# A change to a kernel

A Trainium2 kernel in raw Bass. Each change is traced through the code before it is run; then its result is given, and at the end why.

## The inputs

From the reference program:

~~~python
D_MODEL = 1024
BATCH = 1
SEQ = 512
DEPTH = 1
HGRN_HEADS = 4
HGRN_DK = 128
HGRN_DV = 128
HGRN_WIDTH = HGRN_HEADS * HGRN_DV
HGRN_CHUNK = 64
ATT_HEADS = 8
ATT_DH = 64
ATT_WIDTH = ATT_HEADS * ATT_DH
IDX_HEADS = 8
IDX_DIM = 64
TOPK_MAX = 256
Q_BLOCK = 128
N_BUCKETS = 32
MAX_DISTANCE = 128
MIX_WIDTH = HGRN_WIDTH + ATT_WIDTH
FFN_HIDDEN = -(-8 * D_MODEL // (3 * 256)) * 256
EPS = 1e-6
PROJ_SIZES = (HGRN_HEADS * HGRN_DK,
              HGRN_HEADS * HGRN_DK,
              HGRN_WIDTH,
              HGRN_WIDTH,
              ATT_WIDTH,
              ATT_WIDTH,
              ATT_WIDTH,
              IDX_HEADS * IDX_DIM,
              IDX_DIM,
              IDX_HEADS)
PROJ_TOTAL = sum(PROJ_SIZES)
PROJ_SPLITS = tuple(int(v) for v in np.cumsum(PROJ_SIZES)[:-1])
kernel_name = "hymba_hgrn2_dsa_sandwich_block"
_drawn_inputs = setup_inputs
def setup_inputs(seed: int = 0) -> dict:
    key = jax.random.key(seed)
    ks = jax.random.split(key, 14)
    f32 = jnp.float32
    n = lambda k, shape, s: jax.random.normal(k, shape, f32) * s
    return {
        "x": n(ks[0], (BATCH, SEQ, D_MODEL), 1.0),
        "w_in": n(ks[1], (DEPTH, D_MODEL, PROJ_TOTAL), D_MODEL ** -0.5),
        "lb_logits": n(ks[2], (DEPTH + 1, HGRN_HEADS * HGRN_DK), 0.5),
        "hgrn_gnorm": 1.0 + n(ks[3], (DEPTH, HGRN_DV), 0.1),
        "rel_bias": n(ks[4], (N_BUCKETS, ATT_HEADS), 0.5),
        "w_o": n(ks[5], (DEPTH, MIX_WIDTH, D_MODEL), MIX_WIDTH ** -0.5),
        "norm_pre_mix": 1.0 + n(ks[6], (DEPTH, D_MODEL), 0.1),
        "norm_post_mix": 1.0 + n(ks[7], (DEPTH, D_MODEL), 0.1),
        "norm_pre_ffn": 1.0 + n(ks[8], (DEPTH, D_MODEL), 0.1),
        "norm_post_ffn": 1.0 + n(ks[9], (DEPTH, D_MODEL), 0.1),
        "w_gate": n(ks[10], (DEPTH, D_MODEL, FFN_HIDDEN), D_MODEL ** -0.5),
        "w_up": n(ks[11], (DEPTH, D_MODEL, FFN_HIDDEN), D_MODEL ** -0.5),
        "w_down": n(ks[12], (DEPTH, FFN_HIDDEN, D_MODEL), FFN_HIDDEN ** -0.5),
    }
def setup_inputs(seed=0):
    import zlib
    import numpy as np
    out = dict(_drawn_inputs(seed))
    spreads = {}
    factors = {}
    for name, (base, spread) in spreads.items():
        noise = np.random.default_rng([zlib.crc32(name.encode()), seed]).standard_normal(out[name].shape)
        drawn = base * np.exp(spread * noise) if base else spread * noise
        out[name] = __import__('jax').numpy.asarray(drawn.astype(out[name].dtype))
    for name, factor in factors.items():
        out[name] = (out[name] * factor).astype(out[name].dtype)
    return out
~~~

## The kernel

This version passes the check below. Parts that the changes do not touch are left out, as marked.

~~~python
from contextlib import ExitStack
import numpy as np
import concourse.bass as bass
from concourse import mybir
P = 128
F32 = mybir.dt.float32
F32R = mybir.dt.float32r
U32 = mybir.dt.uint32
ALU = mybir.AluOpType
ACT = mybir.ActivationFunctionType
HEADS_A, DK = 4, 128
HEADS_B, DH = 8, 64
# ... lines 13 to 25 left out
def hymba_layer(nc, x, w_in, lb_logits, hgrn_gnorm, rel_bias, w_o, norm_pre_mix, norm_post_mix,
                norm_pre_ffn, norm_post_ffn, w_gate, w_up, w_down, onehot, out):
    _, S, D = x.shape
    F = w_gate.shape[2]
    TB = S // P
    KT = D // P
    FT = F // P
    W = HEADS_A * DK
    TOP = min(TOPK_MAX, S // 4)
    assert (S, D, W, TB, KT, FT, TOP) == (512, 1024, 512, 4, 8, 22, 128)
# ... lines 36 to 44 left out
    SEG = {"f": W, "q": 0, "i": 2 * W, "g": 3 * W, "aq": 4 * W, "ak": 5 * W, "av": 6 * W, "iq": 7 * W}
# ... lines 46 to 50 left out
    for c in range(FT // 2):
        chunks += [("gate", c), ("up", c)]
    J_DN = len(chunks)
    chunks += [("down", c) for c in range(FT // 2)]
# ... lines 55 to 84 left out
    NB = 9
    STEPS = [("one", c) for c in range(NB)] + [("all", NB)] + [("two", c) for c in range(NB)]
    STEPS += [("all", c) for c in range(NB + 1, FT // 2)]
    ND = len(STEPS)
    MID = NB
    with ExitStack() as ctx:
        def sb(name, shape, dt=F32):
            return ctx.enter_context(nc.sbuf_tensor(name, shape, dt))
        def sem(name):
            return ctx.enter_context(nc.semaphore(name))
        PS = ctx.enter_context(nc.psum_tensor("PS", [P, 8, 512], F32))
        with ExitStack() as low:
            hT_f = low.enter_context(nc.sbuf_tensor("hT_f", [P, 2 * KT * S], F32))
        hT_hi = sb("hT_hi", [P, KT, S], F32R)
        hT_lo = sb("hT_lo", [P, KT, S], F32R)
        with ExitStack() as low:
            W_f = low.enter_context(nc.sbuf_tensor("W_f", [P, 6, CH], F32))
        with ExitStack() as low:
            W_r = low.enter_context(nc.sbuf_tensor("W_r", [P, 6, CH], F32R))
        raw = sb("raw", [P, 2, CH])
        w_hi = sb("w_hi", [P, 2, CH], F32R)
        w_lo = sb("w_lo", [P, 2, CH], F32R)
        N1, N2 = FT * 2 * S, 7936
        low = ExitStack()
        A1 = low.enter_context(nc.sbuf_tensor("A1", [P, N1], F32))
        low.close()
        with ExitStack() as low:
            low.enter_context(nc.sbuf_tensor("A1_front", [P, 6144], F32))
            QK = low.enter_context(nc.sbuf_tensor("QK", [P, 3, HEADS_B, S], F32R))
        with ExitStack() as low:
            low.enter_context(nc.sbuf_tensor("A1_most", [P, 18432], F32))
            w_x = low.enter_context(nc.sbuf_tensor("w_x", [P, 2, CH], F32R))
        ff_lo = sb("ff_lo", [P, FT, S], F32R)
        s_w = sb("s_w", [P, 2 * S_HI], F32R)
        s_t = sb("s_t", [P, 4, 1024], F32R)
        with ExitStack() as low:
            A2_r = low.enter_context(nc.sbuf_tensor("A2_r", [P, N2], F32R))
        A2 = sb("A2", [P, N2])
        with ExitStack() as low:
            ah0 = low.enter_context(nc.sbuf_tensor("ah0", [P, 1024], F32R))
        ident = sb("ident", [P, P])
        lmask = sb("lmask", [P, len(LEVELS), 2, 64])
        mirror = sb("mirror", [P, P])
        M0 = sb("M0", [P, P])
        iw = sb("iw", [P, TB, HEADS_B])
        ss = sb("ss", [P, 40])
        ms = sb("ms", [P, 40])
        rstd = sb("rstd", [P, 40])
        mhalf = sb("mhalf", [P, 16])
        lbt = sb("lbt", [P, 2, HEADS_A])
        lbw = sb("lbw", [P, 6, HEADS_A])
        gn = sb("gn", [P, 1])
        eB = sb("eB", [P, HEADS_A, TB])
        top8 = sb("top8", [P, 8])
        far = sb("far", [P, HEADS_B])
        nm = sb("nm", [P, UNITS])
        sm = sb("sm", [P, UNITS])
        al0 = sb("al0", [P, 512], F32R)
        rs = sb("rs", [P, UNITS])
        def a1(o, n):
            return A1[:, o:o + n]
        QS, QX, KS = QK[:, 0], QK[:, 1], QK[:, 2]
        gT, ya, av = a1(0, 2048), a1(2048, 2048), a1(4096, 2048)
        ROW = 96
        gain_row, gain_in_last, pick_last, iwT = A1[ROW:ROW + 1, 4096:5120], A1[0:ROW + 1, 4096:5120], A1[0:ROW + 1, 6144:6144 + P], a1(5120, 512)
        V = a1(6144, 2048)
        Z = [a1(8192, 2048), a1(10240, 2048)]
        A = a1(19456, 2048)
        Vn = a1(21504, 1024).rearrange("p (m n) -> p m n", m=2)
        Sd = a1(12288, 2048).rearrange("p (c n) -> p c n", c=TB)
        Kn = a1(14336, 1536).rearrange("p (c n) -> p c n", c=TB - 1)
        St = a1(15872, 1536).rearrange("p (c n) -> p c n", c=TB - 1)
        xin = a1(18432, 4096).rearrange("p (t d) -> p t d", t=TB)
        rl = [a1(18432, 512), a1(18944, 512), a1(3072, 512)]
        DOT_BANK = (4, 5, 7)
        BM = [a1(18432, 512), a1(18944, 512), a1(3072, 512)]
        QK_BANK = (7, 1, 0)
# ... lines 162 to 165 left out
        qT, kT = A2[:, 0:2048], A2[:, 2048:4096]
        x2 = A2[:, 0:4096].rearrange("p (t d) -> p t d", t=TB)
        bT = A2[:, 4096:6144]
# ... lines 169 to 174 left out
        oh_sb, tab, g_sb = A2[0:N_BUCKETS, 4096:4736], A2[0:N_BUCKETS, 4736:4744], A2[0:HEADS_B, 4768:5408]
        gain_mid = A2[:, 4096:6144].rearrange("p (a d) -> p a d", a=2)
        sig = [A2[:, 4096:4608], A2[:, 4608:5120]]
        mixed, shared = A2[:, 5120:5632], A2[:, 5632:5888]
        fraw = [a1(f * S, S) for f in range(FT)]
        xsum = a1(4096, 2048).rearrange("p (k t) -> p k t", k=KT)
        SC = {1: A2[:, 6144:6400], 2: A2[:, 6400:6784], 3: A2[:, 6784:7296]}
        gain_out = A2[:, 6144:7168]
        raw_ikw = A2[:, 7296:7296 + KT * IKW]
        Bh = A2[:, 0:4096].rearrange("p (h c) -> p h c", h=HEADS_B)
        T_HI = {1: s_t[:, 0, :], 2: s_t[:, 1, :], 3: w_lo[:, 1, 0:1024], 4: A2_r[:, 5888:6912]}
        T_LO = {1: s_t[:, 2, :], 2: s_t[:, 3, :], 3: w_lo[:, 1, 1024:2048], 4: A2_r[:, 6912:7936]}
        T_RAW = {1: a1(20480, 1024), 2: a1(21504, 1024), 3: a1(2048, 1024), 4: A2[:, 6912:7936]}
# ... lines 188 to 213 left out
        s_dve = sem("dve_chain")
# ... lines 215 to 279 left out
        s_si = sem("gate_silu")
        s_fr = sem("ff_raw_ready")
# ... lines 282 to 300 left out
        s_row = sem("ff_row_sums_ready")
# ... lines 302 to 352 left out
        def raw_src(j):
# ... lines 354 to 362 left out
            lo = c * 256 + SEG.get(kind, 0)
            return src[:, lo:lo + 256].rearrange("(k p) n -> p k n", p=P)
# ... lines 365 to 374 left out
            else:
                eng.wait_ge(s_raw[ring_of(j) % 2], 16 * (ring_of(j) // 2 + 1))
        W_SLOT = {J_FF - 1: 2, J_FF: 0, J_FF + 1: 1, J_FF + 2: 3, J_FF + 3: 0}
        def w_slot(j):
            return W_SLOT.get(j, j % 2)
        def slot_free(eng, j):
            before = [i for i in range(j) if w_slot(i) == w_slot(j)]
            if before:
                used(eng, before[-1])
            elif w_slot(j) >= 2:
                eng.wait_ge(s_pv, UNITS)
        def w_split(j):
            if w_slot(j) == 2:
                return view(w_x[:, 0, :], j), view(w_x[:, 1, :], j)
            if w_slot(j) == 3:
                return view(s_w[:, 0:CH], j), view(s_w[:, CH:2 * CH], j)
            return view(w_hi[:, w_slot(j), :], j), view(w_lo[:, w_slot(j), :], j)
        def ring3(n):
            return W_f[:, RING[n % 3], :]
        def ring3_lo(n):
            return W_r[:, RING[n % 3], :]
        WL = (0, 3, 2, 4)
        def step_raw(d):
            return W_f[:, WL[d % 4], :]
        def step_lo(d):
            return W_r[:, WL[d % 4], :]
        def step_hi(d):
            return (s_w[:, 0:CH], W_r[:, 1, :], s_t[:, 0:2, :].rearrange("p i n -> p (i n)"))[d % 3]
        def rows_hi(d):
            return (ah0[:, :], W_r[:, 5, 0:1024], s_t[:, 2, :])[d % 3]
        def rows_lo(d):
            return (al0[:, :], W_r[:, 5, 1024:1536], s_t[:, 3, 0:512])[d % 3]
        def pair_raw(c):
            return a1(2 * c * S, 2 * S).rearrange("p (b n) -> p b n", b=4)
        def pair_lo(c):
            return ff_lo[:, 2 * c:2 * c + 2, :].rearrange("p f n -> p (f n)")
        def row_sums_of(t, c):
            return t[:, 512 * c:512 * (c + 1)]
        def kept(c):
            if c < 4:
                rows = hT_f[:, 4096 * (c // 2) + 1024 * (c % 2):4096 * (c // 2) + 1024 * (c % 2 + 1)]
                return rows.rearrange("p (k n) -> p k n", k=2)[:, :, S // 2:S]
            return a1(11264 + S_HI + 512 * (c - 4), 512).rearrange("p (k n) -> p k n", k=2)
        def pieces(t):
            return t.rearrange("p (k n) -> p k n", n=256)
        def down_landed(eng, d):
            eng.wait_ge(s_dw[d % 4], sum(32 if STEPS[e][0] == "one" else 16 for e in range(d % 4, d + 1, 4)))
        def steps_done(eng, n):
            if n == NB:
                eng.wait_ge(s_acc, 4)
            else:
                eng.wait_ge(s_step, n - (n > NB))
        def sums_before(d):
            return sum(STEPS[e][0] != "all" for e in range(d + 1))
        def block_raw(n):
            return ring3(n).rearrange("p (k c) -> p k c", k=KT)
        def block_lo(n):
            return ring3_lo(n).rearrange("p (k c) -> p k c", k=KT)
        def block_hi(n):
            return s_w[:, n % 2 * S_HI:n % 2 * S_HI + CH].rearrange("p (k c) -> p k c", k=KT)
        def sums_raw(n):
            return W_f[:, SUMS[n % 2], 0:1536].rearrange("p (i k c) -> p i k c", i=3, k=4)
        def sums_lo_of(n):
            return W_r[:, SUMS[n % 2], 0:1536].rearrange("p (i k c) -> p i k c", i=3, k=4)
        def sums_hi(n):
            return s_w[:, n % 2 * S_HI + CH:(n % 2 + 1) * S_HI].rearrange("p (i k c) -> p i k c", i=3, k=4)
        def raw3_landed(eng, n):
            eng.wait_ge(s_raw3[n % 3], 16 * (n // 3 + 1))
        def results_of(n):
            y, z, f = S_BANKS[n % 2]
            return PS[:, y:z + 1, 0:256], PS[:, f, :].rearrange("p (t n) -> p t n", t=2)
        def halves(t):
            return t.rearrange("p (t n) -> p t n", t=2)
        def view(t, j):
# ... lines 449 to 466 left out
        ctx.enter_context(nc.allow_non_contiguous_dma(reason="lower bounds and group gains go one per partition"))
        block = ctx.enter_context(nc.Block())
# ... lines 469 to 519 left out
        def _(pool):
# ... lines 521 to 538 left out
            pool.tensor_tensor(w_split(0)[1][:, 0:4, :], raw_view(0)[:, 0:4, :], w_split(0)[0][:, 0:4, :].bitcast(F32),
                               ALU.subtract).then_inc(s_lo_half, 1)
# ... lines 541 to 596 left out
            for u in range(UNITS):
# ... lines 598 to 606 left out
                pool.tensor_tensor(BM[u % 3][:, 0:n], M, Bh[:, h, (TB - 1 - b) * P:S], ALU.subtract).then_inc(s_bm, 1)
# ... lines 608 to 616 left out
            pool.dma_start(x2_d, A2[:, 0:TB * D]).then_inc(s_x2s, 16)
# ... lines 618 to 620 left out
            steps_done(pool, NB)
            pool.dma_start(A2[:, 0:TB * D], x2_d).then_inc(s_x2r, 16)
# ... lines 623 to 626 left out
        def _(act):
# ... lines 628 to 820 left out
            def gate_sigmoid(f, bank):
                act.wait_ge(s_gu, 2 * (f // 2) * 2 + (f % 2) + 1)
                if f >= 2:
                    act.wait_ge(s_fr, f - 1)
# ... lines 825 to 832 left out
                act.wait_ge(s_sum, 2 * n + 2)
                act.activation(block_hi(n)[:, :, P:2 * P], block_raw(n)[:, :, P:2 * P], ACT.Copy).then_inc(s_wh[2], 1)
            def pass_on(n, step):
                y, z, f = S_BANKS[n % 2]
                to, of, scale = ((PS[:, f, 256:512], PS[:, y, 0:256], -1.0), (PS[:, f, 0:256], PS[:, f, 256:512], 1.0),
                                 (PS[:, z, 0:256], PS[:, f, 256:512], -1.0))[step]
                act.wait_ge(s_prod, 3 * n + step + 1)
                act.activation(to, of, ACT.Copy, scale=scale).then_inc(s_seed, 1)
            def columns_of_step_hi(d):
                kind, c = STEPS[d]
                if kind == "all":
                    down_landed(act, d)
                else:
                    act.wait_ge(s_dsum, sums_before(d))
                if kind == "one":
                    if c == 4:
                        act.wait_ge(s_gu2, 2 * NS)
                    act.activation(kept(c), pieces(step_raw(d)[:, 1536:2048]), ACT.Copy)
                if d < 2:
                    act.wait_ge(s_gu2, 2 * (NS - 1))
                elif d == 2:
                    act.wait_ge(s_prod, 3 * NS)
                else:
                    steps_done(act, d - 2)
                n = 1536 if kind == "two" else CH
                act.activation(step_hi(d)[:, 0:n], step_raw(d)[:, 0:n], ACT.Copy).then_inc(s_dhi, 1)
            def rows_of_step_hi(d):
                kind, c = STEPS[d]
                if d == 1:
                    act.wait_ge(s_p7, NS)
                elif d == 2:
                    act.wait_ge(s_prod, 3 * NS)
                elif d >= 3:
                    steps_done(act, d - 2)
                if kind == "one":
                    act.wait_ge(s_row, c + 1)
                    act.activation(rows_hi(d)[:, 0:512], row_sums_of(A2, c), ACT.Copy)
                    act.activation(rows_hi(d)[:, 512:1024], a1(2 * c * S, S), ACT.Copy).then_inc(s_fhi, 1)
                elif kind == "two":
                    act.wait_ge(s_dsum, sums_before(d))
                    act.activation(rows_hi(d)[:, 0:768], a1(2 * c * S + 256, 768), ACT.Copy).then_inc(s_fhi, 1)
                else:
                    act.wait_ge(s_fr, 2 * c + 2)
                    act.activation(rows_hi(d), a1(2 * c * S, 2 * S), ACT.Copy).then_inc(s_fhi, 1)
            split(J_FF + 2)
            gate_sigmoid(0, 0)
            gate_sigmoid(1, 1)
            split(J_FF + 3)
            act.wait_ge(s_t4, 3)
            act.activation(s_t[:, 0:2, :], a1(20480, 2048).rearrange("p (i n) -> p i n", i=2), ACT.Copy).then_inc(s_thi, 1)
            act.activation(T_HI[4], T_RAW[4], ACT.Copy).then_inc(s_thi, 1)
            act.wait_ge(s_gu, 4)
            act.activation(T_HI[3], T_RAW[3], ACT.Copy).then_inc(s_thi, 1)
            gate_sigmoid(2, S_BANKS[0][1])
            gate_sigmoid(3, S_BANKS[0][2])
            first_hi(0)
            sums_to_hi(0)
            last_hi(0)
            for n in range(NS):
                if n:
                    pass_on(n - 1, 2)
                if n + 1 < NS:
                    first_hi(n + 1)
                else:
                    rows_of_step_hi(0)
                if n == 0:
                    act.wait_ge(s_si, 4)
                if n == 1:
                    act.wait_ge(s_fr, 4)
                pass_on(n, 0)
                if n + 1 < NS:
                    sums_to_hi(n + 1)
                else:
                    columns_of_step_hi(0)
                if n % 2:
                    act.wait_ge(s_cut, n)
                    act.wait_ge(s_gu2, 2 * n)
                    if n > 1:
                        act.wait_ge(s_fr, n + 3)
                    act.activation(halves(sig[0]), results_of(n - 1)[0], ACT.Sigmoid).then_inc(s_fs, 1)
                    act.activation(sig[1], mixed, ACT.Sigmoid).then_inc(s_fs, 1)
                pass_on(n, 1)
                if n + 1 < NS:
                    if n:
                        act.wait_ge(s_gu2, 2 * n)
                    last_hi(n + 1)
                act.wait_ge(s_p7, n + 1)
                if n:
                    act.wait_ge(s_cut, n)
                act.activation(shared, PS[:, S_BANKS[n % 2][0], 256:512], ACT.Copy).then_inc(s_p7s, 1)
            columns_of_step_hi(1)
            pass_on(NS - 1, 2)
            rows_of_step_hi(1)
            for d in range(2, ND):
                if d <= MID:
                    rows_of_step_hi(d)
                    columns_of_step_hi(d)
                else:
                    columns_of_step_hi(d)
                    rows_of_step_hi(d)
                if d == MID + 1:
                    act.wait_ge(s_acc, 1)
                    for t in range(2):
                        act.activation(first_sum[:, 512 * t:512 * (t + 1)], PS[:, 2 * t, :], ACT.Copy).then_inc(s_u, 1)
                    for t in range(2):
                        act.wait_ge(s_join, 3 + t)
# ... lines 939 to 954 left out
        def _(dve):
# ... lines 956 to 960 left out
            def split(j):
                dve.wait_ge(s_hi, j + 1)
                hi, lo = w_split(j)
                dve.tensor_tensor(lo, raw_view(j), hi.bitcast(F32), ALU.subtract).then_inc(s_lo, 1)
            def turn_lo(n, banks, t):
                dve.wait_ge(s_hhi, n + 1)
                dve.tensor_tensor(hT_lo[:, :, t * P:(t + 1) * P],
                                  PS[:, banks:banks + 2, :].rearrange("p a (k t) -> p (a k) t", t=P),
                                  hT_hi[:, :, t * P:(t + 1) * P].bitcast(F32), ALU.subtract).then_inc(s_hlo, 1)
# ... lines 970 to 976 left out
            def split_first_rest_lo():
                dve.wait_ge(s_hi, 1)
                hi, lo = w_split(0)
                dve.tensor_tensor(lo[:, 4:8, :], raw_view(0)[:, 4:8, :], hi[:, 4:8, :].bitcast(F32),
                                  ALU.subtract).then_inc(s_lo, 1)
# ... lines 982 to 998 left out
            for r in range(2):
                o = dve.tensor_tensor(lbt[:, r, :], lbt[:, r, :], lbw[:, 0, :], ALU.subtract)
# ... lines 1001 to 1042 left out
            def later_states():
                dve.wait_ge(s_T, len(LEVELS))
                dve.wait_ge(s_st0, 1)
                for c in range(1, TB - 1):
                    dve.wait_ge(s_kv, c + 1)
                    for h in range(HEADS_A):
                        own = slice(h * P, (h + 1) * P)
                        o = dve.scalar_tensor_tensor(out=St[:, c, own], in0=St[:, c - 1, own], scalar=eB[:, h, c:c + 1],
                                                     in1=PS[:, 4 + c, own], op0=ALU.mult, op1=ALU.add)
                    o.then_inc(s_st, 1)
                    dve.wait_ge(s_st, c)
            def diagonal():
                dve.wait_ge(s_const, 3)
                for c in range(TB):
                    dve.wait_ge(s_lvl, c + 1)
                    own = (ident, mirror)[c % 2]
                    dve.copy_predicated(Sd[:, c, :].rearrange("p (h t) -> p h t", t=P),
                                        own[:, :].bitcast(U32).unsqueeze(1).to_broadcast([P, HEADS_A, P]),
# ... lines 1061 to 1069 left out
            def stack_lo(g, heads=(0, 1)):
# ... lines 1071 to 1075 left out
                for e in heads[:1] if kind == "ikw" else heads:
                    dve.wait_ge(s_sth, before + (2 if kind == "ikw" else e + 1))
                    p, i = ps[e * DH:(e + 1) * DH, :], 0 if kind == "ikw" else 2 * h + e
                    if kind in ("iq", "aq"):
                        hi = (QX[DH:P, i, :] if e else QS[0:DH, i, :]).bitcast(F32)
                        outs = (QS[DH:P, i, :], QX[0:DH, i, :])
                    else:
                        hi, outs = KS[0:DH, i, :].bitcast(F32), (KS[DH:P, i, :],)
                    for t in outs[:1] if kind == "aq" else outs:
                        o = dve.scalar_tensor_tensor(out=t, in0=p, scalar=scale, in1=hi, op0=ALU.mult,
                                                     op1=ALU.subtract)
# ... lines 1087 to 1118 left out
            def y_lo_a(h):
                dve.wait_ge(s_yha, h + 1)
                dve.tensor_tensor(hT_lo[:, h, :], hb(gT, h), hT_hi[:, h, :].bitcast(F32), ALU.subtract).then_inc(s_yla, 1)
            def y_lo_b(b):
                dve.wait_ge(s_yhi, b + 1)
                dve.tensor_tensor(hT_lo[:, 4:8, b * P:(b + 1) * P],
                                  PS[:, 6, :].rearrange("p (k t) -> p k t", t=P),
                                  hT_hi[:, 4:8, b * P:(b + 1) * P].bitcast(F32), ALU.subtract).then_inc(s_ylo, 1)
# ... lines 1127 to 1234 left out
                dve.scalar_tensor_tensor(out=x2[:, k, :], in0=scr[k], scalar=rstd[:, 4 + k:5 + k],
                                         in1=x2[:, k, :], op0=ALU.mult, op1=ALU.add).then_inc(s_x2, 1)
            def norm_x2(k):
                dve.wait_ge(s_rs, norm("ffn", k))
                dve.wait_ge(s_x2, k + 1)
                dve.scalar_tensor_tensor(out=scr[k], in0=x2[:, k, :], scalar=rstd[:, 8 + k:9 + k],
                                         in1=gain_mid[:, 1, :], op0=ALU.mult, op1=ALU.mult).then_inc(s_hx, 1)
            add_mix(0)
            norm_x2(0)
            add_mix(1)
            norm_x2(1)
            add_mix(2)
            turn_lo(TB, 0, 0)
            turn_lo(TB + 1, 2, 1)
            norm_x2(2)
            add_mix(3)
            split(J_FF + 1)
            norm_x2(3)
            turn_lo(TB + 2, 4, 2)
            dve.wait_ge(s_hlo, TB + 2)
            dve.tensor_tensor(xsum, hT_hi[:, :, 0:S // 2].bitcast(F32), hT_lo[:, :, 0:S // 2].bitcast(F32),
                              ALU.add).then_inc(s_xs, 1)
            turn_lo(TB + 3, 6, 3)
            def silu(f, bank):
                dve.wait_ge(s_fs, f + 1)
                dve.tensor_tensor(sig[f % 2], PS[:, bank, :], sig[f % 2], ALU.mult).then_inc(s_si, 1)
                dve.wait_ge(s_si, f + 1)
            def ff_mul(f, bank):
                dve.wait_ge(s_gu, 4 * (f // 2) + 2 + f % 2 + 1)
                dve.tensor_tensor(fraw[f], PS[:, bank, :], sig[f % 2], ALU.mult).then_inc(s_fr, 1)
            def tiles_of(t):
                return t.rearrange("p (k t n) -> p t k n", k=4, t=2)
            def late_rows(a):
                return PS[:, 4 + a:8:2, :].rearrange("p t (k n) -> p t k n", n=P)
            def early(a):
                return xsum[:, 4 * a:4 * a + 4, :].rearrange("p k (t n) -> p t k n", t=2)
            def row_sums():
                r1, r2, r4 = [tiles_of(T_RAW[i]) for i in (1, 2, 4)]
                dve.wait_ge(s_xs, 1)
                link(dve.tensor_tensor(r1, late_rows(0), early(0), ALU.subtract))
                dve.tensor_tensor(r2, late_rows(1), r1, ALU.subtract).then_inc(s_t4, 1)
                dve.wait_ge(s_t4, 1)
                dve.tensor_tensor(r4, early(1), r2, ALU.subtract).then_inc(s_t4, 1)
                dve.tensor_tensor(tiles_of(T_RAW[3]), r2, early(0), ALU.subtract).then_inc(s_t4, 1)
            def row_sums_lo(n, lo, of, hi):
                dve.wait_ge(s_thi, n + 1)
                dve.tensor_tensor(lo, of, hi.bitcast(F32), ALU.subtract).then_inc(s_tlo, 1)
            def block_sums(n):
                raw3_landed(dve, n)
                if n >= 2:
                    dve.wait_ge(s_prod, 3 * (n - 1))
                else:
                    dve.wait_ge(s_gu, 4 * n + 4)
                w = block_raw(n)
                corner = bass.AP(tensor=w.tensor, offset=w.offset, ap=[w.ap[0], [4 * 256 + P, 2], [256, 4], [1, P]])
                own = sums_raw(n)
                link(dve.tensor_tensor(own[:, 0:2], corner, w[:, 0:4, P:2 * P].unsqueeze(1).to_broadcast([P, 2, 4, P]),
                                       ALU.add))
                dve.tensor_tensor(own[:, 2], own[:, 1], w[:, 0:4, 0:P], ALU.add).then_inc(s_sum, 1)
                dve.wait_ge(s_sum, 2 * n + 1)
                dve.tensor_tensor(w[:, 0:4, P:2 * P], own[:, 2], w[:, 4:8, 0:P], ALU.add).then_inc(s_sum, 1)
            def columns_lo(n, i):
                dve.wait_ge(s_wh[2 if i else 0], n + 1)
                if i == 0:
                    dve.wait_ge(s_sum, 2 * n + 2)
                c = slice(i * P, (i + 1) * P)
                dve.tensor_tensor(block_lo(n)[:, :, c], block_raw(n)[:, :, c], block_hi(n)[:, :, c].bitcast(F32),
                                  ALU.subtract).then_inc(s_wl[2 if i else 0], 1)
            def sums_lo(n):
                dve.wait_ge(s_wh[1], n + 1)
                dve.tensor_tensor(sums_lo_of(n), sums_raw(n), sums_hi(n).bitcast(F32), ALU.subtract).then_inc(s_wl[1], 1)
            def cut(n):
                dve.wait_ge(s_gu2, 2 * n + 1)
                dve.wait_ge(s_p7s, n + 1)
                if n and n % 2 == 0:
                    dve.wait_ge(s_fr, n + 4)
                dve.tensor_tensor(halves(mixed), results_of(n)[1], shared.unsqueeze(1).to_broadcast([P, 2, 256]),
                                  ALU.subtract).then_inc(s_cut, 1)
                dve.wait_ge(s_cut, n + 1)
            def take(n):
                first = results_of(n)[0]
                if n % 2 == 0:
                    dve.wait_ge(s_fs, n + 5)
                    link(dve.tensor_tensor(halves(sig[0]), first, halves(sig[0]), ALU.mult))
                    dve.wait_ge(s_fs, n + 6)
                    dve.tensor_tensor(sig[1], mixed, sig[1], ALU.mult).then_inc(s_free, 1)
                    dve.wait_ge(s_free, n // 2 + 1)
                else:
                    dve.wait_ge(s_gu2, 2 * n + 2)
                    dve.tensor_tensor(halves(fraw[n + 3]), first, halves(sig[0]), ALU.mult).then_inc(s_fr, 1)
                    dve.tensor_tensor(fraw[n + 4], mixed, sig[1], ALU.mult).then_inc(s_fr, 1)
            def ff_row_sums(c):
                if c == 0:
                    dve.wait_ge(s_x2s, 16)
                dve.wait_ge(s_fr, FT if c == NB - 1 else 2 * c + 2)
                p = pair_raw(c)
                own = pieces(row_sums_of(A2, c))
                link(dve.tensor_tensor(own, p[:, 0:2][:, ::-1], p[:, 1:4:2][:, ::-1], ALU.subtract))
                dve.tensor_tensor(p[:, 1], own[:, 0], p[:, 0], ALU.subtract).then_inc(s_row, 1)
            def step_sums(d):
                kind, c = STEPS[d]
                down_landed(dve, d)
                q = step_raw(d).rearrange("p (q n) -> p q n", q=4)
                if kind == "one":
                    link(dve.tensor_tensor(q[:, 2], q[:, 2], q[:, 1], ALU.add))
                    dve.tensor_tensor(q[:, 1], q[:, 0], q[:, 1], ALU.add)
                    dve.tensor_tensor(q[:, 3], q[:, 2], q[:, 0], ALU.add).then_inc(s_dsum, 1)
                else:
                    p = pair_raw(c)
                    dve.tensor_tensor(pieces(q[:, 2]), kept(c), pieces(q[:, 0]), ALU.add)
                    dve.tensor_tensor(p[:, 1], p[:, 1], p[:, 2], ALU.add).then_inc(s_dsum, 1)
            def columns_of_step_lo(d):
                n = 1536 if STEPS[d][0] == "two" else CH
                dve.wait_ge(s_dhi, d + 1)
                dve.tensor_tensor(step_lo(d)[:, 0:n], step_raw(d)[:, 0:n], step_hi(d)[:, 0:n].bitcast(F32),
                                  ALU.subtract).then_inc(s_dlo, 1)
            def rows_of_step_lo(d):
                kind, c = STEPS[d]
                hi = rows_hi(d).bitcast(F32)
                dve.wait_ge(s_fhi, d + 1)
                if kind == "one":
                    dve.tensor_tensor(row_sums_of(A2_r, c), row_sums_of(A2, c), hi[:, 0:512], ALU.subtract)
                    dve.tensor_tensor(rows_lo(d), a1(2 * c * S, S), hi[:, 512:1024], ALU.subtract).then_inc(s_flo, 1)
                elif kind == "two":
                    dve.tensor_tensor(pair_lo(c)[:, 256:1024], a1(2 * c * S + 256, 768), hi[:, 0:768],
                                      ALU.subtract).then_inc(s_flo, 1)
                else:
                    dve.tensor_tensor(pair_lo(c), a1(2 * c * S, 2 * S), hi, ALU.subtract).then_inc(s_flo, 1)
            def join_first_sweep():
                one, three = [[x[:, 512 * t:512 * (t + 1)] for t in range(2)] for x in (first_sum, third_sum)]
                dve.wait_ge(s_acc, 2)
                for t in range(2):
                    dve.wait_ge(s_u, t + 1)
                    dve.tensor_tensor(one[t], PS[:, 1 + 2 * t, :], one[t], ALU.add).then_inc(s_join, 1)
                dve.wait_ge(s_acc, 3)
                for t in range(2):
                    dve.wait_ge(s_join, t + 1)
                    dve.tensor_tensor(PS[:, 4 + 2 * t, :], PS[:, 4 + 2 * t, :], one[t], ALU.add).then_inc(s_join, 1)
                dve.wait_ge(s_acc, 4)
                for t in range(2):
                    dve.tensor_tensor(PS[:, 1 + 2 * t, :], PS[:, 5 + 2 * t, :], one[t], ALU.subtract).then_inc(s_join, 1)
                for t in range(2):
                    dve.wait_ge(s_join, 5 + t)
                    dve.wait_ge(s_u, 3 + t)
                    dve.tensor_tensor(PS[:, 5 + 2 * t, :], PS[:, 5 + 2 * t, :], three[t],
                                      ALU.subtract).then_inc(s_join, 1)
            split(J_FF + 2)
            row_sums()
            silu(0, 0)
            ff_mul(0, 2)
            silu(1, 1)
            ff_mul(1, 3)
            row_sums_lo(0, s_t[:, 2:4, :], a1(20480, 2048).rearrange("p (i n) -> p i n", i=2), s_t[:, 0:2, :])
            row_sums_lo(1, T_LO[4], T_RAW[4], T_HI[4])
            split(J_FF + 3)
            row_sums_lo(2, T_LO[3], T_RAW[3], T_HI[3])
            block_sums(0)
            silu(2, S_BANKS[0][1])
            silu(3, S_BANKS[0][2])
            columns_lo(0, 0)
            sums_lo(0)
            columns_lo(0, 1)
            ff_mul(2, S_BANKS[1][1])
            ff_mul(3, S_BANKS[1][2])
            for n in range(NS):
                if n + 1 < NS:
                    block_sums(n + 1)
                if n:
                    cut(n - 1)
                if n + 1 < NS:
                    columns_lo(n + 1, 0)
                    sums_lo(n + 1)
                else:
                    step_sums(1)
                    columns_of_step_lo(0)
                if n:
                    take(n - 1)
                if n + 1 < NS:
                    columns_lo(n + 1, 1)
                if n % 2 == 0 and n // 2 < NB - 1:
                    ff_row_sums(n // 2)
                if n + 2 == NS:
                    step_sums(0)
                    rows_of_step_lo(0)
            columns_of_step_lo(1)
            rows_of_step_lo(1)
            cut(NS - 1)
            take(NS - 1)
            step_sums(2)
            for d in range(2, MID):
                rows_of_step_lo(d)
                if d + 1 < MID:
                    step_sums(d + 1)
                columns_of_step_lo(d)
                if d == 4:
                    ff_row_sums(NB - 1)
            rows_of_step_lo(MID)
            columns_of_step_lo(MID)
            step_sums(MID + 1)
            join_first_sweep()
            for d in range(MID + 1, ND):
                if d + 1 < ND and STEPS[d + 1][0] == "two":
                    step_sums(d + 1)
                columns_of_step_lo(d)
                rows_of_step_lo(d)
            dve.wait_ge(s_x2r, 16)
            dve.wait_ge(s_go, 16)
            for t in range(TB):
                o = fin[:, t % 2, D:2 * D]
                if t < TB - 1:
                    dve.wait_ge(s_ss, norm("out", t))
                    link(dve.tensor_tensor(o, PS[:, 2 * t:2 * t + 2, :].rearrange("p a n -> p (a n)"), gain_out,
                                           ALU.mult))
                else:
                    for half in range(2):
                        c = slice(half * 512, (half + 1) * 512)
                        dve.wait_ge(s_sqh, 2 * half + 1)
                        link(dve.tensor_tensor(o[:, c], PS[:, 2 * t + half, :], gain_out[:, c], ALU.mult))
                dve.wait_ge(s_rs, norm("out", t))
                for half in range(2):
                    c = slice(half * 512, (half + 1) * 512)
                    dve.scalar_tensor_tensor(out=x2[:, t, c], in0=o[:, c], scalar=rstd[:, 12 + t:13 + t],
                                             in1=x2[:, t, c], op0=ALU.mult, op1=ALU.add).then_inc(s_fin, 1)
        @block.tensor
        def _(pe):
            def passes(k, lhs, rhs, out, first, last):
                for n, (a, b) in enumerate(((0, 1), (1, 0), (0, 0))):
                    o = pe.matmul(out, lhs[a], rhs[b], start=(first and n == 0), stop=(last and n == 2))
                return o
            def feature_group(w, m, M, bank, lo, hi, done, beside=None):
                for k in range(KT):
                    o = passes(k, [x[:, k, m * M:(m + 1) * M] for x in w],
                               [hT[:, k, lo:hi] for hT in (hT_hi, hT_lo)], PS[0:M, bank, lo:hi],
# ... lines 1468 to 1747 left out
            for j in range(J_FF, J_FF + 4):
                pe.wait_ge(s_lo, j + 1)
                for m in range(2):
                    if j == J_FF + 2:
                        pe.wait_ge(s_t4, 3)
                    elif j == J_FF + 3:
                        pe.wait_ge(s_fr, m + 1)
                    feature_group(w_split(j), m, P, GATE_UP_BANKS[j][m], S // 2 if j < J_FF + 2 else 0, S, s_gu)
            def block_product(n, i, fresh=False):
# ... lines 1757 to 1759 left out
                if i in (5, 6, 7):
                    own = (7, 5, 6).index(i)
                    hi, lo = sums_hi(n)[:, own], sums_lo_of(n)[:, own]
                else:
                    k0, c = {1: (0, slice(0, P)), 2: (4, slice(0, P)), 3: (0, slice(P, 2 * P)), 4: (4, slice(P, 2 * P))}[i]
                    hi, lo = block_hi(n)[:, k0:k0 + 4, c], block_lo(n)[:, k0:k0 + 4, c]
                if i in (1, 2, 3):
                    k0, t = {1: (0, 0), 2: (4, 0), 3: (4, 256)}[i]
                    xs = [x[:, k0:k0 + 4, t:t + 256] for x in (hT_hi, hT_lo)]
                else:
                    at = {4: 4, 5: 1, 6: 2, 7: 3}[i]
                    xs = [x[at].rearrange("p (k t) -> p k t", k=4) for x in (T_HI, T_LO)]
                for k in range(4):
                    for p, (a, b) in enumerate(((0, 1), (1, 0), (0, 0))):
                        o = pe.matmul(out, (hi, lo)[a][:, k, :], xs[b][:, k, :], start=(fresh and k == 0 and p == 0),
                                      stop=(k == 3 and p == 2), skip_group_check=True)
                return o
            pe.wait_ge(s_tlo, 3)
            for n in range(NS):
                pe.wait_ge(s_wl[0], n + 1)
                if n >= 2 and n % 2 == 0:
                    pe.wait_ge(s_free, n // 2)
                elif n >= 2:
                    pe.wait_ge(s_fr, n + 2)
                block_product(n, 1, True).then_inc(s_prod, 1)
                if n:
                    pe.wait_ge(s_wl[2], n)
                    pe.wait_ge(s_seed, 3 * n)
                    block_product(n - 1, 4).then_inc(s_gu2, 1)
                    block_product(n - 1, 3).then_inc(s_gu2, 1)
                pe.wait_ge(s_wl[1], n + 1)
                pe.wait_ge(s_seed, 3 * n + 1)
                block_product(n, 6).then_inc(s_prod, 1)
                block_product(n, 2)
                block_product(n, 7).then_inc(s_p7, 1)
                pe.wait_ge(s_seed, 3 * n + 2)
                block_product(n, 5).then_inc(s_prod, 1)
            def step_product(d, i, start=False, tiles=(0, 1)):
                kind, c = STEPS[d]
                if kind == "one":
                    row, col = {1: (2, 0), 5: (0, 1), 6: (3, 3), 7: (1, 2)}[i]
                    lo = (pieces(row_sums_of(A2_r, c))[:, row] if row < 2 else pieces(rows_lo(d))[:, row - 2])
                else:
                    row, col = {2: (1, 0), 3: (0, 1), 4: (2, 2)}[i]
                    lo = pieces(pair_lo(c))[:, 1 + row]
                hi = pieces(rows_hi(d))[:, row]
                w = [x[:, 512 * col:512 * (col + 1)] for x in (step_hi(d), step_lo(d))]
                bank = {1: 0, 2: 0, 3: 1, 4: 4, 5: 5, 6: 1, 7: 4}[i]
                for t in tiles:
                    for p, (a, b) in enumerate(((0, 1), (1, 0), (0, 0))):
                        o = pe.matmul(PS[:, bank + 2 * t, :], (hi, lo)[a][:, t * P:(t + 1) * P], w[b],
                                      start=(start and p == 0), stop=(p == 2), skip_group_check=True)
                return o
            def step_rows(d, t, ks=(0, 1), some=(0, 1)):
                c = STEPS[d][1]
                w = [view(x, J_DN + c) for x in (step_hi(d), step_lo(d))]
                x = [x.rearrange("p (f n) -> p f n", f=2) for x in (rows_hi(d), pair_lo(c))]
                for k in ks:
                    for half in some:
                        for p, (a, b) in enumerate(((0, 1), (1, 0), (0, 0))):
                            o = pe.matmul(PS[:, 2 * t + half, :], x[a][:, k, t * P:(t + 1) * P],
                                          w[b][:, k, half * 512:(half + 1) * 512], start=False,
                                          stop=(p == 2), skip_group_check=True)
                return o
            def step_ready(d):
                pe.wait_ge(s_dlo, d + 1)
                pe.wait_ge(s_flo, d + 1)
            step_ready(0)
            pe.wait_ge(s_free, NS // 2)
            step_product(0, 7, True)
            pe.wait_ge(s_wl[2], NS)
            pe.wait_ge(s_seed, 3 * NS)
            block_product(NS - 1, 4).then_inc(s_gu2, 1)
            block_product(NS - 1, 3).then_inc(s_gu2, 1)
            step_product(0, 5, True)
            step_product(0, 1, True, (0,))
            pe.wait_ge(s_fr, FT - 1)
            step_product(0, 1, True, (1,))
            step_product(0, 6, True).then_inc(s_step, 1)
            for d in range(1, NB - 1):
# ... lines 1840 to 1843 left out
            step_ready(NB - 1)
            for i in (1, 6, 7, 5):
                step_product(NB - 1, i).then_inc(s_acc, 1)
# ... lines 1847 to 1852 left out
            for d in range(MID + 1, MID + NB):
# ... lines 1854 to 1895 left out
~~~

## The check

Each version is built for the chip and then run in the instruction-level simulator with its race detector on. The run must end, and the outputs must be finite and agree with the reference within bounds. A version can fail by a data race, a semaphore race, a deadlock, NaN or inf, wrong values, a read of memory that it has not written, or a refusal by the build. The simulator fills memory that was never written with NaN and refuses most reads of bytes that still belong to an earlier tile.

## Change 1, to the kernel above

~~~diff
--- before.py
+++ after.py
@@ -123,6 +123,10 @@
         with ExitStack() as low:
             ah0 = low.enter_context(nc.sbuf_tensor("ah0", [P, 1024], F32R))
         ident = sb("ident", [P, P])
+        with ExitStack() as low:
+            ninth_r = low.enter_context(nc.sbuf_tensor("ninth_r", [P, 512], F32R))
+        with ExitStack() as low:
+            ninth_f = low.enter_context(nc.sbuf_tensor("ninth_f", [P, 512], F32))
         lmask = sb("lmask", [P, len(LEVELS), 2, 64])
         mirror = sb("mirror", [P, P])
         M0 = sb("M0", [P, P])
@@ -408,8 +412,10 @@
             return a1(2 * c * S, 2 * S).rearrange("p (b n) -> p b n", b=4)
         def pair_lo(c):
             return ff_lo[:, 2 * c:2 * c + 2, :].rearrange("p f n -> p (f n)")
-        def row_sums_of(t, c):
-            return t[:, 512 * c:512 * (c + 1)]
+        def row_sums(c):
+            return ninth_f[:, :] if c == 8 else A2[:, 512 * c:512 * (c + 1)]
+        def row_sums_r(c):
+            return ninth_r[:, :] if c == 8 else A2_r[:, 512 * c:512 * (c + 1)]
         def kept(c):
             if c < 4:
                 rows = hT_f[:, 4096 * (c // 2) + 1024 * (c % 2):4096 * (c // 2) + 1024 * (c % 2 + 1)]
@@ -866,7 +872,7 @@
                     steps_done(act, d - 2)
                 if kind == "one":
                     act.wait_ge(s_row, c + 1)
-                    act.activation(rows_hi(d)[:, 0:512], row_sums_of(A2, c), ACT.Copy)
+                    act.activation(rows_hi(d)[:, 0:512], row_sums(c), ACT.Copy)
                     act.activation(rows_hi(d)[:, 512:1024], a1(2 * c * S, S), ACT.Copy).then_inc(s_fhi, 1)
                 elif kind == "two":
                     act.wait_ge(s_dsum, sums_before(d))
@@ -1268,7 +1274,7 @@
                 return PS[:, 4 + a:8:2, :].rearrange("p t (k n) -> p t k n", n=P)
             def early(a):
                 return xsum[:, 4 * a:4 * a + 4, :].rearrange("p k (t n) -> p t k n", t=2)
-            def row_sums():
+            def late_row_sums():
                 r1, r2, r4 = [tiles_of(T_RAW[i]) for i in (1, 2, 4)]
                 dve.wait_ge(s_xs, 1)
                 link(dve.tensor_tensor(r1, late_rows(0), early(0), ALU.subtract))
@@ -1326,9 +1332,9 @@
             def ff_row_sums(c):
                 if c == 0:
                     dve.wait_ge(s_x2s, 16)
-                dve.wait_ge(s_fr, FT if c == NB - 1 else 2 * c + 2)
+                dve.wait_ge(s_fr, 2 * c + 2)
                 p = pair_raw(c)
-                own = pieces(row_sums_of(A2, c))
+                own = pieces(row_sums(c))
                 link(dve.tensor_tensor(own, p[:, 0:2][:, ::-1], p[:, 1:4:2][:, ::-1], ALU.subtract))
                 dve.tensor_tensor(p[:, 1], own[:, 0], p[:, 0], ALU.subtract).then_inc(s_row, 1)
             def step_sums(d):
@@ -1353,7 +1359,7 @@
                 hi = rows_hi(d).bitcast(F32)
                 dve.wait_ge(s_fhi, d + 1)
                 if kind == "one":
-                    dve.tensor_tensor(row_sums_of(A2_r, c), row_sums_of(A2, c), hi[:, 0:512], ALU.subtract)
+                    dve.tensor_tensor(row_sums_r(c), row_sums(c), hi[:, 0:512], ALU.subtract)
                     dve.tensor_tensor(rows_lo(d), a1(2 * c * S, S), hi[:, 512:1024], ALU.subtract).then_inc(s_flo, 1)
                 elif kind == "two":
                     dve.tensor_tensor(pair_lo(c)[:, 256:1024], a1(2 * c * S + 256, 768), hi[:, 0:768],
@@ -1379,7 +1385,7 @@
                     dve.tensor_tensor(PS[:, 5 + 2 * t, :], PS[:, 5 + 2 * t, :], three[t],
                                       ALU.subtract).then_inc(s_join, 1)
             split(J_FF + 2)
-            row_sums()
+            late_row_sums()
             silu(0, 0)
             ff_mul(0, 2)
             silu(1, 1)
@@ -1411,7 +1417,7 @@
                     take(n - 1)
                 if n + 1 < NS:
                     columns_lo(n + 1, 1)
-                if n % 2 == 0 and n // 2 < NB - 1:
+                if n % 2 == 0:
                     ff_row_sums(n // 2)
                 if n + 2 == NS:
                     step_sums(0)
@@ -1426,8 +1432,6 @@
                 if d + 1 < MID:
                     step_sums(d + 1)
                 columns_of_step_lo(d)
-                if d == 4:
-                    ff_row_sums(NB - 1)
             rows_of_step_lo(MID)
             columns_of_step_lo(MID)
             step_sums(MID + 1)
@@ -1798,7 +1802,7 @@
                 kind, c = STEPS[d]
                 if kind == "one":
                     row, col = {1: (2, 0), 5: (0, 1), 6: (3, 3), 7: (1, 2)}[i]
-                    lo = (pieces(row_sums_of(A2_r, c))[:, row] if row < 2 else pieces(rows_lo(d))[:, row - 2])
+                    lo = (pieces(row_sums_r(c))[:, row] if row < 2 else pieces(rows_lo(d))[:, row - 2])
                 else:
                     row, col = {2: (1, 0), 3: (0, 1), 4: (2, 2)}[i]
                     lo = pieces(pair_lo(c))[:, 1 + row]
~~~

### Trace

1. The hunks, in order.
- Allocation: `ninth_r` ([P, 512], F32R) and `ninth_f` ([P, 512], F32) are added after `ident`, each inside its own `with ExitStack() as low:`, ahead of `lmask`, `mirror`, `M0` and the small tensors.
- Helpers: `row_sums_of` becomes `row_sums(c)` and `row_sums_r(c)`; for c = 8 they give `ninth_f` and `ninth_r` in place of `A2[:, 4096:4608]` and `A2_r[:, 4096:4608]`.
- ScalarE `rows_of_step_hi`: reads `row_sums(c)` after `s_row >= c + 1`.
- VectorE `row_sums()` is renamed `late_row_sums()`.
- `ff_row_sums`: the `s_fr` wait for c = 8 drops from `FT` = 22 to 18; the output is `row_sums(c)`.
- `rows_of_step_lo`: writes `row_sums_r(c)`, reads `row_sums(c)`.
- The call site of the renamed function.
- The `NS` loop: the guard `n // 2 < NB - 1` is dropped.
- The call `ff_row_sums(NB - 1)` at `d == 4` is removed.
- TensorE `step_product`: reads `row_sums_r(c)` as a stationary operand.

2. Where the new tensors lie. The kernel's idiom is that a tensor in a closed `low` stack shares its start with the next allocation: `A2_r` is closed and `A2 = sb("A2", ...)` follows over the same bytes, and `rows_of_step_lo` depends on that. So `ninth_r` and `ninth_f` share 512 × 4 = 2048 bytes per partition, starting where `lmask` starts. Both stacks close, so the kept total does not grow.

3. What those 2048 bytes cover. `lmask` is `len(LEVELS) × 2 × 64 × 4` = 512 bytes per level. The value of `LEVELS` is in lines left out. With four or more levels the new tensors lie inside `lmask`. With fewer, the run continues into `mirror` (512), `M0` (512), `iw` (128), `ss`, `ms`, `rstd`. Three levels end at 1536 + 512 = 2048, the end of `mirror`; two levels end at 1024 + 512 + 512 = 2048, the end of `M0`. Does it reach `rstd`, which the last lines read as `rstd[:, 12 + t:13 + t]`? Only with one level: 512 + 512 + 512 + 128 + 160 + 160 = 1984 would put `rstd` inside. `later_states` waits on `s_T >= len(LEVELS)`, which points to several levels, though the number is not printed.

4. Overlap with `ah0`. `ah0` is a closed 4096-byte tensor starting at `ident`. `ident` takes 512 bytes, so the new tensors occupy offsets 512 to 2559 from the start of `ah0`, that is elements 128 to 639 of `ah0`. `rows_hi(d)` returns `ah0[:, :]` when `d % 3 == 0`, so steps d = 0, 3, 6, 9, … write those bytes. Is the ninth row sum live across one of those writes?

5. The value of `NS`, which sets when `ff_row_sums(8)` runs. It is defined in lines left out but follows from the counts. `ff_mul(0..3)` raise `s_fr` to 4; each odd `take(n)` writes `fraw[n + 3]` and `fraw[n + 4]`. The last is `take(NS - 1)` writing `fraw[21]`, so NS − 1 + 4 = 21 and NS = 18. `s_fr` ends at 4 + 2 × 9 = 22 = `FT`, which agrees.

6. The loop by hand. n = 0: `ff_row_sums(0)` waits `s_fr >= 2`, met. n = 8: `take(7)` brings `s_fr` to 12, `ff_row_sums(4)` needs 10. n = 16: `take(15)` writes `fraw[18]`, `fraw[19]`, `s_fr` = 20; `ff_row_sums(8)` now runs and needs 18 for `fraw[16]`, `fraw[17]`, written by `take(13)`. The wait is met by earlier VectorE work, so no deadlock arises. `s_row` reaches 9, once per c in order 0 to 8, so `act.wait_ge(s_row, c + 1)` keeps its meaning. The removed call at `d == 4` takes only its own `s_fr` wait with it; that wait protected `sig[0]`, which c = 8 no longer touches.

7. The write into `ninth_f` against step 0. In trip n = 16 VectorE runs `link(dve.tensor_tensor(own, ...))` into `ninth_f`, then reads `own[:, 0]`, raises `s_row` to 9, then `step_sums(0)` and `rows_of_step_lo(0)`, since n + 2 == NS. ScalarE calls `rows_of_step_hi(0)` in its trip n = 17. For d = 0 none of the `d == 1`, `d == 2`, `d >= 3` waits applies; it waits `s_row >= 1` and writes `rows_hi(0)[:, 0:512]` and `[:, 512:1024]`, all of `ah0`.

8. What orders the two writes. Ahead of `rows_of_step_hi(0)` ScalarE's waits are `s_prod >= 51` in `pass_on(16, 2)`, `s_p7 >= 17`, `s_cut >= 16`, and `s_gu2 >= 32` and `s_sum >= 36` around `last_hi(17)`. `s_cut` = 16 comes from `cut(15)` and `s_sum` = 36 from `block_sums(17)`, both early in VectorE's trip 16. `s_prod` = 51 is `block_product(16, 5)`, behind `s_wl[0] >= 17`, `s_wl[1] >= 17` and `s_wl[2] >= 16`, raised in VectorE trips 15 and 14. All of these precede `ff_row_sums(8)` on the VectorE queue, so ScalarE's write is not held behind it. In the other direction `ff_row_sums(8)` waits only on `s_fr` ahead of its write of `ninth_f`, and VectorE first waits on `s_fhi >= 1` in `rows_of_step_lo(0)`, two calls later. VectorE's earlier waits in trip 16 are on `s_wh`, `s_p7s >= 16` and `s_gu2 >= 32`; the printed `s_wh[2]` increment for block 17 is issued in ScalarE's trip 16, before `rows_of_step_hi(0)`. The Trainium skill, in Trainium Architecture — The Big Picture, states that engines run in parallel and are ordered only through semaphores. ScalarE's write of `ah0[128:640]` and VectorE's write and read of `ninth_f` therefore share bytes with no order: a data race.

9. The values, had the race gone unreported. If ScalarE writes first, `rows_of_step_lo(0)` reads `hi` elements 128 to 639 holding row sums of pair 8, and `step_product(0, ...)` uses them. If VectorE writes first, the sums are lost. Either way steps 3 and 6 rewrite `ah0` before `rows_of_step_hi(8)` reads `ninth_f`, a read of bytes last written under another name. At d = 8 `ninth_r` is written in place over `ninth_f` after `s_fhi >= 9`, while `rows_hi(8)` is `s_t[:, 2, :]`; at d = 9 the `ah0` write waits only `steps_done(act, 7)`, while TensorE may still read `ninth_r` for step 8, a second race.

10. Remaining places. The rename removes the clash between the outer `row_sums(c)` and the inner function, and its one printed call is updated. The operands are SBUF, start at partition 0 and keep the shapes and dtypes of the slices they replace. Other callers of `row_sums_of` could sit only in lines left out.

11. Weighing. The unordered pair of step 8 exists on every schedule and comes first, at the second of the two writes. On one ordering the simulator could instead refuse the read of `ah0` in `rows_of_step_lo(0)` as holding another tensor's bytes, but the conflicting write precedes that read. The stale read at d = 8, the race at d = 9 and wrong values come later. The forecast is a data race between `ninth_f` and `ah0`.

Verdict before the run: it fails with a data race (chance of passing: 3 in 100).

### Result

The version failed with a data race.

~~~text
RaceCondition: Single-core race (core 0)
WRITE(ah0) without proper synchronization with prior op WRITE(ninth_f) which is DVE instruction #586, but this WRITE is only synchronized with DVE instructions through #580.
Prior Instruction I-2825 : DVE TensorTensor wait:S[ff_raw_ready]>=18 out=[dt.float32@ninth_f_set:[[512, 128], [1, 512]]] in=[dt.float32@A1_set+8448:[[22528, 128], [-256, 2], [1, 256]], dt.float32@A1_set+8960:[[22528, 128], [-512, 2], [1, 256]]] op=AluOpType.subtract  update:S[dve_chain]++1
Current Instruction I-1349 : ACT Activation wait:S[ff_row_sums_ready]>=1 out=[dt.float32r@ah0_set:[[1024, 128], [1, 512]]] in=[dt.float32@A2_set:[[7936, 128], [1, 512]], 0, 1, 0] func=ActivationFunctionType.Copy 
~~~

## Trying a fix

Step 8 of the trace found this. DVE #586, I-2825 waiting `ff_raw_ready >= 18`, writes `ninth_f`; I-1349, waiting `ff_row_sums_ready >= 1`, writes `ah0` synchronized only through #580. Disjoint bytes past `ah0`, also clear of `rstd` and `al0`, cure this and step 9's d = 9 race.

~~~diff
--- before.py
+++ after.py
@@ -125,6 +125,8 @@
         ident = sb("ident", [P, P])
         with ExitStack() as low:
+            low.enter_context(nc.sbuf_tensor("ninth_r_front", [P, 896], F32R))
             ninth_r = low.enter_context(nc.sbuf_tensor("ninth_r", [P, 512], F32R))
         with ExitStack() as low:
+            low.enter_context(nc.sbuf_tensor("ninth_f_front", [P, 896], F32))
             ninth_f = low.enter_context(nc.sbuf_tensor("ninth_f", [P, 512], F32))
         lmask = sb("lmask", [P, len(LEVELS), 2, 64])
@@ -132,8 +134,4 @@
         M0 = sb("M0", [P, P])
         iw = sb("iw", [P, TB, HEADS_B])
-        ss = sb("ss", [P, 40])
-        ms = sb("ms", [P, 40])
-        rstd = sb("rstd", [P, 40])
-        mhalf = sb("mhalf", [P, 16])
         lbt = sb("lbt", [P, 2, HEADS_A])
         lbw = sb("lbw", [P, 6, HEADS_A])
@@ -144,6 +142,11 @@
         nm = sb("nm", [P, UNITS])
         sm = sb("sm", [P, UNITS])
+        rs = sb("rs", [P, UNITS])
+        sb("ninth_gap", [P, max(1, 960 - 128 * len(LEVELS))])
+        ss = sb("ss", [P, 40])
+        ms = sb("ms", [P, 40])
+        rstd = sb("rstd", [P, 40])
+        mhalf = sb("mhalf", [P, 16])
         al0 = sb("al0", [P, 512], F32R)
-        rs = sb("rs", [P, UNITS])
         def a1(o, n):
             return A1[:, o:o + n]
~~~

`ident` plus 896 elements reaches the end of `ah0`, so the ninth sums occupy elements 1024 to 1535 from `ident`. The norm tensors and `al0` move beyond them. The gap likely costs 256 bytes per partition with seven levels, near the SBUF limit. `UNITS` is likely 32. A left-out late use of `mirror`, `M0` or another covered small tensor, or an exhausted SBUF, is the main risk; the semaphore counts stay unchanged. Chance of passing: 77 in 100.

The patched version passed the check.

The run confirms that the ninth sums no longer meet `ah0`; the patched version was not run on a chip. The patch cures the fault and adds no waits. The early `ff_row_sums(8)` stays; the cost is a gap tensor, by the forecast 256 bytes. That `mirror`, `M0` and the other covered tensors are dead by then, and the sizes of `LEVELS` and `UNITS`, were guesses at left-out lines. The moves were not tested one by one.

## Why change 1 failed

The rule that decides it comes from the Trainium skill, Trainium Architecture — The Big Picture: engines are ordered only through semaphores. Before the change the ninth sums lay in `A2[:, 4096:4608]`, outside `ah0`, and the wait for `FT` kept them from `sig[0]` until its last reader. A chip would be harmed: by the code, steps 3 and 6 of the down sweep overwrite the sums before its step 8 reads them, in either order (not run).

The trace in hindsight. The forecast of the trace was right, for the right cause: steps 4 and 8 decide it, and both hold on the pair that the message names.

Step 9 is false in "waits only `steps_done(act, 7)`": step 9 of the sweep is of kind "all" and also waits `s_fr >= 20`, long since met, so that race stands (not run). Step 8's list of VectorE's waits in trip 16 is incomplete: `block_sums(17)` also waits on `raw3_landed` and `s_prod >= 48`. The message shows the `ninth_f` write as the prior one, so neither wait held it behind the `ah0` write.

Step 5 derived NS = 18 without its definition, and step 8 rested on unprinted waits in `first_hi` and `sums_to_hi`; the message agrees with both. Step 3 stays open, since `LEVELS` is not printed. The result settles step 11: the race at the second write came before any refused read.

To carry over. When a tensor is added in a closed `ExitStack`, lay its bytes against every other tensor that spans the same addresses, not only the next allocation. Then check that each use of those bytes for other contents is ordered, around each filling of the new tensor, before its first write or after its last read.
